# A change to a kernel

A Trainium2 kernel in raw Bass. Each change is traced through the code before it is run; then its result is given, and at the end why.

## The inputs

From the reference program:

~~~python
D_MODEL = 1024
BATCH = 1
SEQ = 1024
DEPTH = 1
EPS = 1e-6
POOL_WINDOWS = (2, 4, 8, 16)
POOL_GROUP = D_MODEL // 8
POOL_WIDTH = len(POOL_WINDOWS) * POOL_GROUP
DIL_PAIRS = ((128, 1), (512, 4), (2048, 16))
DIL_HEADS_PER_GROUP = 4
DIL_HEADS = len(DIL_PAIRS) * DIL_HEADS_PER_GROUP
DIL_HEAD_DIM = 64
DIL_QKV_WIDTH = DIL_HEADS * DIL_HEAD_DIM
DIL_OUT_WIDTH = DIL_HEADS_PER_GROUP * DIL_HEAD_DIM
REL_BUCKETS = 32
REL_MAX_DIST = 2048
SB_HEADS = 4
SB_HEAD_DIM = 128
SB_WIDTH = SB_HEADS * SB_HEAD_DIM
SB_BLOCK = 128
S5_WIDTH = D_MODEL // 2
S5_CH = 16
S5_GROUPS = S5_WIDTH // S5_CH
S5_STATE = 64
FFN_HIDDEN = ((8 * D_MODEL + 3 * 256 - 1) // (3 * 256)) * 256
N_BRANCHES = 4
IN_WIDTH = POOL_WIDTH + 3 * DIL_QKV_WIDTH + 3 * SB_WIDTH + S5_WIDTH
BRANCH_WIDTHS = (POOL_WIDTH, DIL_OUT_WIDTH, SB_WIDTH, S5_WIDTH)
BRANCH_WIDTH = sum(BRANCH_WIDTHS)
DN_HEAD_DIM = 128
DN_WIDTH = D_MODEL // 2
DN_HEADS = DN_WIDTH // DN_HEAD_DIM
SHORT_CONV = 4
GLA_VAL_DIM = 128
def setup_inputs(seed=0):
    out = dict(first_inputs(seed))
    for name, value in second_inputs(seed + 1).items():
        if name != "x":
            out[name + "_2"] = value
    return out
def setup_inputs(seed=0):
    import zlib
    import numpy as np
    out = dict(_drawn_inputs(seed))
    spreads = {}
    factors = {'pool_scale': 3.018,
     's5_a_re': 200.0,
     's5_a_im': 62.72,
     's5_log_dt': 64.0,
     's5_b_re': 64.0,
     's5_b_im': 64.0,
     's5_c_re': 64.0,
     's5_c_im': 64.0,
     'ffn_norm_g': 2.955}
    for name, (base, spread) in spreads.items():
        noise = np.random.default_rng([zlib.crc32(name.encode()), seed]).standard_normal(out[name].shape)
        drawn = base * np.exp(spread * noise) if base else spread * noise
        out[name] = jnp.asarray(drawn.astype(out[name].dtype))
    for name, factor in factors.items():
        out[name] = (out[name] * factor).astype(out[name].dtype)
    return out
~~~

## The kernel

This version passes the check below. Parts that the changes do not touch are left out, as marked.

~~~python
import math
import numpy as np
import concourse.bass as bass
from concourse import mybir
from concourse.alu_op_type import AluOpType as ALU
F32 = mybir.dt.float32
F32R = mybir.dt.float32r
I32 = mybir.dt.int32
ACT = mybir.ActivationFunctionType
AXX = mybir.AxisListType.X
T = 1024
NEG = -1.0e30
# ... lines 13 to 17 left out
DILS = (1, 4, 16)
HN_ = (0, 2, 1, 3)
# ... lines 20 to 34 left out
def shape_constants():
# ... lines 36 to 46 left out
    c["tpos"] = np.broadcast_to(np.arange(T, dtype=np.float32), (128, T))
    cnt = np.zeros((128, 4, 16), np.float32)
    for g, w in enumerate((2, 4, 8, 16)):
        cnt[:, g, :] = np.float32(1.0) / np.minimum(np.arange(16) + 1, w).astype(np.float32)
    c["cnt"] = cnt.reshape(128, 64)
    hot = np.zeros((32, 3, 384), np.float32)
    pen = np.full((128, 3, 384), NEG, np.float32)
    for g, d in enumerate(DILS):
        b = t5_buckets(d)
        for dist in range(129):
            hot[b[dist], g, dist + 127] = 1.0
            pen[:, g, dist + 127] = 0.0
    c["hot"] = np.concatenate([hot.reshape(32, 1152), np.zeros((96, 1152), np.float32)])
# ... lines 60 to 65 stand in the diff
EARLY_DIL = ((1, 2), (1, 4))
EARLY_SB = ((2, 2), (2, 4), (2, 3), (2, 0))
RESIDENT = ((3, 0), (2, 0))
RAW = EARLY_SB[0:3]
EARLY = EARLY_S5 + EARLY_DIL + EARLY_SB
PROJ = [("small", 28)]
for _hp in range(2):
# ... lines 73 to 79 left out
    def tiles(name, fts, kt, k0=0):
        for ft in fts:
            plan.append((name, ft, k0, kt))
    def merge(b, kt, beside=()):
        for ft in range(9):
# ... lines 85 to 95 left out
    tiles("w_in", range(34, 38), 8)
# ... lines 97 to 99 left out
    tiles("w_in", range(0, 4), 8)
    merge(0, 4)
    tiles("w_in", [4, 5], 8)
    for g in range(3):
        tiles("w_in", [10 + 2 * g, 11 + 2 * g, 16 + 2 * g, 17 + 2 * g] + ([6 + 2 * g, 7 + 2 * g] if g < 2 else []), 8)
# ... lines 105 to 107 left out
        tiles("w_in", [22 + h, 26 + h, 30 + h], 8)
# ... lines 109 to 112 left out
    k0 = 0
# ... lines 114 to 121 left out
    k0 = 0
# ... lines 123 to 141 left out
TB = 4 * T
# ... lines 143 to 199 left out
    def give(self, kind, *which):
        return self.count(kind, which, 1)
    def land(self, kind, *which):
        return self.count(kind, which, 16)
    def at(self, kind, which):
        return SEMAPHORE.get(kind, kind), self.value[kind, which] if self.written else 0
class Counted:
    def then_inc(self, *a):
        return self
# ... lines 209 to 212 left out
    def copy(self, *a, **k):
        return self
    def dma_start(self, *a, **k):
        return self
    def matmul(self, *a, **k):
        return self
# ... lines 219 to 228 left out
    def tensor_copy(self, *a, **k):
        return self
    def tensor_reduce(self, *a, **k):
        return self
    def tensor_scalar(self, *a, **k):
        return self
    def tensor_tensor(self, *a, **k):
        return self
    def tensor_tensor_scan(self, *a, **k):
        return self
    def transpose(self, *a, **k):
        return self
# ... lines 241 to 243 left out
    def wait_ge(self, kind, *which):
        if (kind, which) == (self.own, (0,)):
            return
        name, value = self.signals.at(kind, which)
        if value > self.past.get(name, 0):
            self.e.wait_ge(self.signals.sems[name], value)
            self.past[name] = value
    def step(self):
        self.n += 1
        return self.signals.give(self.own, self.n)
# ... lines 254 to 256 left out
    def next_product(self, name, ft, k0=0):
# ... lines 258 to 264 left out
    def take(self, pe, ring, name, *until):
        p = ring[0]
        ring.append(ring.pop(0))
        for x in self.read_by.get(p, ()):
            pe.wait_ge(*x)
        self.read_by[p] = until
        self.place[name] = p
        return self.aps[p]
    def of(self, name):
        return self.aps[self.place[name]]
def build(nc, A, out, scr, spill, bsc, hid):
    from contextlib import ExitStack
    ctx = ExitStack()
    with ctx:
        sig = Signals(lambda kind: ctx.enter_context(nc.semaphore(kind)))
        give, land = sig.give, sig.land
        named = [0]
        def mem(name, addr, shape, dt=F32):
            named[0] += 1
            h = nc.alloc_sbuf_tensor_at(f"{name}_{named[0]}", list(shape), dt, offset=addr)
            return h[tuple(slice(None) for _ in shape)]
# ... lines 286 to 290 left out
        psum = Pairs(pairs)
# ... lines 292 to 294 left out
        ident = mem("ident", base + 1728, [128, 128])
        mod = mem("mod", base + 2240, [128, 48])
        cond = mem("cond", base + 2432, [128, 8])
        comb = mem("comb", base + 2496, [128, 64])
# ... lines 299 to 309 left out
        heap = base0 + 16 * TB
        y_at = heap + 8 * TB
        work_at = heap + 16 * TB
        Y = [mem("yhi", y_at, [128, 4, T], F32R), mem("ylo", y_at + 4 * TB, [128, 4, T], F32R)]
        merged = mem("merged", heap, [128, 8, T])
# ... lines 315 to 319 left out
        def load_weights(sp, i):
# ... lines 321 to 327 left out
            sp.e.dma_start(raws[i % RING][:, 0:kt, :], A[name][ft, :, k0:k0 + kt, :]).then_inc(*land(f"w_raw{i % RING}", i))
        def weights_hi(act, i):
# ... lines 330 to 333 left out
            act.e.copy(whis[place(i)][:, ks, :], raws[i % RING][:, ks, :]).then_inc(*give("w_hi", i))
        def weights_lo(dve, i):
            ks = used_part(i)
            dve.wait_ge("w_hi", i)
            dve.e.tensor_tensor(wlos[place(i)][:, ks, :], raws[i % RING][:, ks, :],
                                whis[place(i)][:, ks, :].bitcast(F32), ALU.subtract).then_inc(*give("w_lo", i))
        def begin_sp(sp, name, ft, k0=0):
# ... lines 341 to 344 left out
        def begin_act(act, name, ft, k0=0):
# ... lines 346 to 349 left out
        def begin_dve(dve, name, ft, k0=0):
            i = dve.next_product(name, ft, k0)
            if 1 <= i and i + 2 < len(PLAN):
                weights_lo(dve, i + 2)
            return i
        dense = [0, 1, 2]
        half = [slice(0, 512), slice(512, 1024)]
# ... lines 357 to 359 left out
        def half_steps(pe, i, ps, xs, hf, order=None, done=True, signal=None):
# ... lines 361 to 370 left out
        def product_steps(pe, ring, name, ft, xs, *until, k0=0, order=None):
            i = pe.next_product(name, ft, k0)
            s, kt = i % RING, PLAN[i][3]
            assert kt == len(xs)
            ps = psum.take(pe, ring, i, *until)
            pe.wait_ge("w_lo", i)
            ins = None
            for at, k in enumerate(order or range(kt)):
                hi, lo, ready = xs[k]
                pe.wait_ge(*ready)
                for n, (w, x) in enumerate(((whis, hi), (whis, lo), (wlos, hi))):
                    for h in range(2):
                        ins = pe.e.matmul(ps[:, h * 512:(h + 1) * 512], w[s][:, k, :], x[:, h * 512:(h + 1) * 512],
                                          start=(at == 0 and n == 0), stop=(at == kt - 1 and n == 2))
                if at == kt - 1:
                    ins.then_inc(*give("prod", i))
                yield
        def product(*args, **kw):
            for _ in product_steps(*args, **kw):
                pass
# ... lines 391 to 406 left out
        def hi_of(act, dst, src, *signal):
            act.e.copy(dst, src).then_inc(*give(*signal))
        def lo_of(dve, dst, src, hi, *signal):
            dve.e.tensor_tensor(dst, src, hi.bitcast(F32), ALU.subtract).then_inc(*give(*signal))
# ... lines 411 to 418 left out
        X = mem("x", heap, [128, 8, T])
# ... lines 420 to 443 left out
        def input_pe(pe):
# ... lines 445 to 451 left out
            steps = [half_steps(pe, i, ps, XNH, 0, done=False) for i, ps in first]
# ... lines 453 to 530 left out
        XNH = [(XH[0][:, k, :], XH[1][:, k, :], (("xn_lo", k, 0), ("xn_lo", k, 1))) for k in range(8)]
        XN = [(hi, lo, ready[1]) for hi, lo, ready in XNH]
# ... lines 533 to 554 left out
            def tt(o, a, b, op):
                dve.wait_ge(*dve.last)
                dve.e.tensor_tensor(o, a, b, op).then_inc(*dve.step())
# ... lines 558 to 679 left out
        for hf in range(2):
            turned = [(f"ut{hf}{fl}{x}", 1) for fl in range(2) for x in range(2)]
# ... lines 682 to 696 left out
        def beside_pe(pe):
# ... lines 698 to 701 left out
            steps = stream()
# ... lines 703 to 901 left out
        def s5_dve(dve):
# ... lines 903 to 905 left out
            for hf in range(2):
# ... lines 907 to 919 left out
                dve.e.scalar_tensor_tensor(flat4(y), flat4(y), -1.0, flat4(cltmp), ALU.mult, ALU.subtract).then_inc(*give("s5_cl", hf))
            dve.wait_ge("s5_cl", 1)
            dve.wait_ge("bsc")
            for hf in range(2):
# ... lines 924 to 936 left out
                dve.e.tensor_tensor(wr, wr, wt, ALU.subtract).then_inc(*give("s5_w", hf, 0))
# ... lines 938 to 958 left out
                S, Cc, P, Q, R = work
# ... lines 960 to 966 left out
                dve.e.tensor_tensor(Q, P, Q, ALU.subtract).then_inc(*give("s5_turn", hf, 0))
# ... lines 968 to 971 left out
                dve.e.tensor_tensor(R, P, R, ALU.subtract).then_inc(*give("s5_turn", hf, 1))
# ... lines 973 to 978 left out
                dve.e.tensor_tensor(R, S, bi, ALU.mult).then_inc(*dve.step())
# ... lines 980 to 982 left out
                dve.e.tensor_tensor(R, S, br, ALU.mult).then_inc(*give("s5_rot", hf))
# ... lines 984 to 997 left out
                dve.e.tensor_tensor(H[0][:, :, 1:128], v8(P)[:, :, 0:127], v8(R)[:, :, 0:127], ALU.subtract).then_inc(*give("s5_h", hf, 0))
                dve.e.tensor_tensor(H[1][:, :, 1:128], v8(Q)[:, :, 0:127], v8(S)[:, :, 0:127], ALU.add).then_inc(*give("s5_h", hf, 1))
# ... lines 1000 to 1025 left out
        def cond_sp(sp, j0):
            adr, _ = COND[j0]
            def load(i):
# ... lines 1029 to 1031 left out
                sp.e.dma_start(adr[i % 3], A["w_ada"][k, :, j * T:(j + 1) * T]).then_inc(*land(f"adr{i % 3}", j0, i))
# ... lines 1033 to 1101 left out
        def merge_act(act, b, clear, branch=None, done=None):
            def gate(ft):
# ... lines 1104 to 1110 left out
                if ft - 2 >= (1 if b == 3 else 0):
                    act.wait_ge("merged", b, ft - 2)
# ... lines 1113 to 1125 left out
        def merge_dve(dve, b, branch=None, beside=iter(()), done=None):
# ... lines 1127 to 1131 left out
            for ft in range(8):
# ... lines 1133 to 1139 left out
                dve.wait_ge("prod", i)
                dve.wait_ge(f"gate_in{ft % 2}" if (b, ft) in EARLY and (b, ft) not in RESIDENT + RAW else "gate", b, ft)
                if b == 3:
                    dve.e.tensor_tensor(merged[:, ft, :], psum.of(i), g, ALU.mult).then_inc(*give("merged", b, ft))
                else:
                    dve.e.tensor_tensor(g, psum.of(i), g, ALU.mult).then_inc(*give("br", b, ft))
                    dve.wait_ge("br", b, ft)
# ... lines 1147 to 1152 stand in the diff
                if done:
                    done(dve, ft)
            for _ in beside:
                pass
        def merge_sp(sp, b, clear, branch=None, beside=iter(())):
            def gate(ft):
                if (b, ft) not in EARLY:
                    begin_sp(sp, "w_gate", b * 8 + ft)
                elif (b, ft) not in RESIDENT:
                    if ft - 2 >= (1 if b == 3 else 0):
                        sp.wait_ge("merged", b, ft - 2)
# ... lines 1164 to 1166 left out
                    sp.e.dma_start(gate_buffer(b, ft), spill[:, 18 + 8 * b + ft, :]).then_inc(*land(f"gate_in{ft % 2}", b, ft))
# ... lines 1168 to 1183 left out
        def early_act(act, gates, into, clear):
            for n, (b, ft) in enumerate(gates):
# ... lines 1186 to 1190 left out
                if (b, ft) in RAW:
                    act.e.copy(into, psum.of(i)).then_inc(*give("gate_raw", b, ft))
# ... lines 1193 to 1200 left out
        def early_sp(sp, gates, into):
            for b, ft in gates:
# ... lines 1203 to 1205 left out
                if (b, ft) not in RESIDENT:
                    sp.wait_ge("gate_raw" if (b, ft) in RAW else "gate", b, ft)
                    sp.e.dma_start(spill[:, 18 + 8 * b + ft, :], into).then_inc(*land("gate_out", b, ft))
# ... lines 1209 to 1221 left out
        def pool_sp(sp):
            sp.wait_ge("merged", 3, 7)
            sp.wait_ge("mod", 1)
            sp.e.dma_start(cnt, A["c_cnt"]).then_inc(*land("c_cnt"))
            sp.e.dma_start(pw, A["pool_w"]).then_inc(*land("c_pw"))
# ... lines 1227 to 1242 left out
        def pool_act(act):
            act.wait_ge("merged", 3, 7)
            act.wait_ge("mod", 1)
            for g in range(4):
# ... lines 1247 to 1250 left out
                act.e.copy(psets[g % 2][0][:, PADW:], psum.of(i)).then_inc(*give("pool_u", g))
# ... lines 1252 to 1259 left out
        def pool_dve(dve):
            dve.wait_ge("merged", 3, 7)
# ... lines 1262 to 1265 left out
            for g in range(4):
# ... lines 1267 to 1285 left out
                dve.e.tensor_tensor(dst[:, PADW:], dst[:, PADW:], u[:, PADW:], ALU.subtract).then_inc(*give("pool_m", g, 2))
                if g >= 1:
                    pool_mix_dve(dve, g - 1)
        def pool_mix_dve(dve, g):
            src = window_tiles(g)[3]
            dve.wait_ge("yp_hi", g)
            lo_of(dve, Y[1][:, g, :], src[:, PADW:], Y[0][:, g, :], "yp_lo", g)
        def pool_rest_sp(sp):
            sp.wait_ge("yp_lo", 3)
        blkm = mem("blk", y_at, [128, 128])
        dbias = mem("dbias", y_at + 512, [128, 4, 256])
        Qs = [mem("Qs", y_at + 4608 + n * 8192, [128, 2, T]) for n in range(2)]
        K2 = mem("K2", y_at + 20992, [128, 2, T])
        Vf = mem("Vf", y_at + 29184, [128, 2, T])
        dil_gate = tile("dgate", y_at + 29184)
        Vt = mem("Vt", y_at + 37376, [128, 8, 256])
# ... lines 1302 to 1314 stand in the diff
            nb = 8 // dil
            return [(v[blk // nb, (blk % nb) * 128:(blk % nb) * 128 + 128, :], o)]
        def dil_stored(eng, u):
            for x in range(2 if u >= 16 else 1):
                eng.wait_ge(f"dil_st{u % 4}{x}", u)
        def dil_sp(sp):
            sp.wait_ge("merged", 0, 7)
            sp.wait_ge("mod", 3)
            sp.e.dma_start(blkm, A["c_blk"]).then_inc(*land("c_blk"))
            def queries(g):
# ... lines 1325 to 1327 left out
                        yield
            for g in range(3):
                sp.wait_ge("bsc")
                if g:
                    sp.wait_ge("dil_sb", 8 * g - 1)
                for n, h in enumerate(HN_):
                    src = bass.AP(tensor=bsc.tensor, offset=bsc.offset + (h * 3 + g) * 384, ap=[[1, 128], [1, 256]])
# ... lines 1335 to 1340 stand in the diff
                for i in range(11):
                    if i > 1:
                        next(side, None)
# ... lines 1344 to 1350 stand in the diff
                for _ in side:
                    pass
        def dil_pe(pe):
            side_ring, s_ring, t_ring, o_ring, k_rings = [2], [3], [1], [0], ([1], [0])
            def queries(ring, g):
                for n, ft in enumerate((4 + 2 * g, 5 + 2 * g)):
                    yield from product_steps(pe, ring, "w_in", ft, XN, ("dil_q", g, n))
            def scores(g, blk):
                u = 8 * g + blk
                W, k0 = dil_width(g, blk)
# ... lines 1361 to 1370 left out
            def values(g, blk):
# ... lines 1372 to 1375 left out
                for h in range(4):
                    pe.wait_ge("dil_e", u, h)
                    for k in range(W // 128):
                        c0 = 256 - W + 128 * k
                        ins = pe.e.transpose(tv[:, h, k, :], dS[u % 3][:, h, c0:c0 + 128], ident)
                ins.then_inc(*give("dil_t", u))
            def outs(g, blk):
                u = 8 * g + blk
                W, k0 = dil_width(g, blk)
                nk = W // 128
# ... lines 1386 to 1395 stand in the diff
                pe.wait_ge("dil_v", g, n)
                transposed(pe, ps, Vf[:, n, :], 8, "dil_vT", g, n)
            for g in range(3):
                if g == 0:
                    drive([queries(dense, 0)])
                for n in range(2):
                    product(pe, k_rings[n], "w_in", 10 + 2 * g + n, XN, ("dil_k", g, n))
                for n, ring in enumerate((side_ring, o_ring)):
                    product(pe, ring, "w_in", 16 + 2 * g + n, XN, ("dil_v", g, n))
                turned(g, 0)
                side = queries(side_ring, g + 1) if g < 2 else early_pe(pe, side_ring, EARLY_DIL)
# ... lines 1407 to 1422 left out
        def dil_act(act):
            def queries(g):
                for n, ft in enumerate((4 + 2 * g, 5 + 2 * g)):
# ... lines 1426 to 1431 left out
                    act.e.copy(Qs[g % 2][:, n, :].rearrange("p (r l) -> p l r", r=DILS[g]),
                               psum.of(i).rearrange("p (l r) -> p l r", r=DILS[g])).then_inc(*give("dil_q", g, n))
                    yield
            def scores(g, blk):
                u = 8 * g + blk
                W, k0 = dil_width(g, blk)
                S, O, st = dS[u % 3], dO[u % 4], dstat[u % 3]
                act.wait_ge("dil_m", u, 1)
                if u >= 4:
# ... lines 1441 to 1447 stand in the diff
                tv = psum.of(f"dilt{u}").rearrange("p (h k q) -> p h k q", h=4, k=2)
                act.wait_ge("dil_t", u)
                if u >= 2:
                    act.wait_ge("dil_o", u - 2)
                act.e.copy(dP[u % 2][:, :, 0:nk, :], tv[:, :, 0:nk, :]).then_inc(*give("dil_p", u))
            act.wait_ge("merged", 0, 7)
            act.wait_ge("mod", 3)
            for g in range(3):
                if g == 0:
                    drive([queries(0)])
                for n in range(4):
# ... lines 1459 to 1463 left out
                    act.e.copy(o, psum.of(i).rearrange("p (l r) -> p l r", r=DILS[g])).then_inc(*give("dil_k" if n < 2 else "dil_v", g, n % 2))
# ... lines 1465 to 1477 left out
        def dil_dve(dve):
            def queries(g):
# ... lines 1480 to 1483 left out
            def scores(g, blk):
                u = 8 * g + blk
                W, k0 = dil_width(g, blk)
                cs = slice(256 - W, 256)
                S, O, st = dS[u % 3], dO[u % 4], dstat[u % 3]
# ... lines 1489 to 1494 left out
                    dve.wait_ge(f"dbias{n}", g)
                dve.e.scalar_tensor_tensor(S[:, :, cs], s4[:, :, cs], 0.125, bv[:, :, cs], ALU.mult, ALU.add).then_inc(*give("dil_sb", u))
                dve.wait_ge("dil_sb", u)
                if g == 2:
                    dve.wait_ge("c_blk")
                    dve.e.tensor_tensor(S[:, :, cs], S[:, :, cs], blkm.unsqueeze(1).to_broadcast([128, 4, 128]), ALU.add).then_inc(*dve.step())
# ... lines 1501 to 1515 stand in the diff
                    dve.wait_ge("dil_o", 8 * g - 1)
                dve.e.tensor_copy(Vt[:, :, 128 * n:128 * n + 128], psum.of(f"dilv{g}{n}").rearrange("p (b f) -> p b f", b=8)).then_inc(*give("dil_vt", g, n))
            dve.wait_ge("ada_mm", 3)
            for g in range(3):
                if g == 0:
                    drive([queries(0)])
# ... lines 1522 to 1525 left out
                turned(g, 0)
                side = queries(g + 1) if g < 2 else early_dve(dve, EARLY_DIL)
                for i in range(11):
                    if i > 1:
                        next(side, None)
                        next(side, None)
                    if i < 8:
                        scores(g, i)
                    if i == 0:
                        turned(g, 1)
                    if 0 <= i - 3 < 8:
# ... lines 1537 to 1547 stand in the diff
        def low_query(dve, h, i):
            dve.e.scalar_tensor_tensor(sb_lows[h][0], psum.of(i), 128.0 ** -0.5, sb_qk[h % 2][0].bitcast(F32), ALU.mult, ALU.subtract).then_inc(*give("sb_ql", h))
        def combine_sp(sp, beside):
            for u in range(20, 24):
# ... lines 1552 to 1576 stand in the diff
        def combine_act(act):
            i = begin_act(act, "w_in", 22)
# ... lines 1579 to 1600 stand in the diff
            tt(dM, dM, m[2], ALU.max)
            dve.wait_ge(*dve.last)
            for g in range(3):
                dve.e.tensor_tensor(dE[:, g, :, :], m[g], dM, ALU.subtract).then_inc(*give("comb_e", g))
            dve.wait_ge("comb_x", 2)
            tt(dD, dE[:, 0, :, :], dn[0], ALU.mult)
            for g in (1, 2):
                tt(dD2, dE[:, g, :, :], dn[g], ALU.mult)
                tt(dD, dD, dD2, ALU.add)
# ... lines 1610 to 1636 stand in the diff
        negU = mem("negU", work_at + TB, [128, 128])
        negO = mem("negO", work_at + TB + 512, [128, 128])
        rU = mem("rU", work_at + TB + 1024, [128, 128], F32R)
        rO = mem("rO", work_at + TB + 1536, [128, 128], F32R)
        sb_qk = [sb_first[0:2], [tile("sbqk", work_at + 6144 + n * TB, F32R) for n in range(2)]]
        low_at = ((y_at + 6 * TB, work_at + 34816), (heap + 4 * TB, heap + 5 * TB), (heap + 6 * TB, heap + 7 * TB), (heap + 4 * TB, heap + 5 * TB))
        sb_lows = [[tile("sblow", at, F32R) for at in pair] for pair in low_at]
        sb_whole = [[tile("sbwhole", at) for at in pair] for pair in low_at]
        sbVt = mem("sbVt", work_at + 14336, [128, 8, 128])
        wk_at = [(work_at + 18432 + 4096 * n, work_at + 18432 + 4096 * n + 2048) for n in range(4)]
# ... lines 1647 to 1650 left out
        def sb_units():
            all_units = []
            for h in range(4):
                for qc in range(2):
                    nk = 4 * qc + 4
# ... lines 1656 to 1661 left out
        def sb_sp(sp):
            sp.wait_ge("merged", 1, 7)
            sp.wait_ge("mod", 5)
            sp.e.dma_start(negU, A["c_negU"]).then_inc(*land("c_negU"))
            for ft in range(4, 8):
                sp.e.dma_start(spill[:, ft - 4, :], merged[:, ft, :]).then_inc(*land(f"away{ft}", "mg"))
# ... lines 1668 to 1672 left out
            for ft in range(4, 8):
                sp.wait_ge(f"away{ft}", "mg")
                sp.e.dma_start(merged[:, ft, :], spill[:, ft - 4, :]).then_inc(*land(f"lane{ft}", "mg"))
        def sb_pe(pe):
            ring, zring, col, oring = [0], [2, 3, 4], [5], [6, 7]
            def scores(u):
                kb, cs = u["kb"], u["cs"]
# ... lines 1680 to 1683 left out
                pe.wait_ge("sb_ql", u["h"])
                pe.wait_ge("sb_kl", u["h"])
                pe.e.matmul(z[:, cs], kT[:, ks], qT[:, u["qs"]], start=True, stop=False)
                pe.e.matmul(z[:, cs], kT[:, ks], qlo[:, u["qs"]], start=False, stop=False)
                pe.e.matmul(z[:, cs], klo[:, ks], qT[:, u["qs"]], start=False, stop=True).then_inc(*give("sb_s", u["n"]))
            def weights(u):
                cs, n = u["cs"], u["n"]
# ... lines 1691 to 1697 left out
                if u["kb"] > 0:
                    c = bank.take(pe, col, f"sbc{n}", ("sb_acc", n, 1))
                    pe.e.matmul(c[:, cs], rO, hi[:, cs], start=True, stop=False)
                    pe.e.matmul(c[:, cs], rO, lo[:, cs], start=False, stop=True).then_inc(*give("sb_e", n, 1))
            def values(u):
                kb, cs, n = u["kb"], u["cs"], u["n"]
# ... lines 1704 to 1707 left out
                pe.e.matmul(ob[:, cs], sbVt[:, kb, :], sbwk[n % 4][0][:, cs], start=u["first"], stop=(kb == 0),
                            skip_group_check=True).then_inc(*give("sb_o", n))
            def qkv(h):
                yield from product_steps(pe, ring, "w_in", 22 + h, XN, ("sb_qc", h))
                yield from product_steps(pe, ring, "w_in", 26 + h, XN, ("sb_kc", h))
                yield from product_steps(pe, ring, "w_in", 30 + h, XN, ("sb_v", h))
            for p in range(2, 8):
                bank.read_by[p] = [x for x in psum.read_by.get(p // 2, ())]
            def turned(h, x):
                ps = bank.take(pe, zring, f"sbvt{h}{x}", ("sb_vt", h, x))
                pe.wait_ge("sb_v", h) if h else pe.wait_ge("sb_q0", 2)
# ... lines 1719 to 1745 left out
        def sb_act(act):
            def scores(u):
                cs, n = u["cs"], u["n"]
# ... lines 1749 to 1752 left out
                act.e.activation(t1[:, cs], z[:, cs], ACT.Abs).then_inc(*act.step())
                act.wait_ge(*act.last)
                act.e.activation(t1[:, cs], t1[:, cs], ACT.Exp, scale=-1.0).then_inc(*act.step())
                act.wait_ge(*act.last)
                act.e.activation(t1[:, cs], t1[:, cs], ACT.Ln, bias=1.0).then_inc(*give("sb_l", n))
            def parts(u):
                cs, n = u["cs"], u["n"]
                _, t2, hi, _ = sbwk[n % 4]
                act.wait_ge("sb_masked" if u["ds"] else "sb_sp", n)
                act.e.copy(hi[:, cs], t2[:, cs]).then_inc(*give("sb_hi", n))
            def weights(u):
                cs, n = u["cs"], u["n"]
                t1, z = sbwk[n % 4][0], bank.of(f"sbz{n}")
                last_e = ("sb_e", n, 1 if u["kb"] > 0 else 0)
                if u["first"]:
                    act.wait_ge(*last_e)
                    act.e.activation(t1[:, cs], z[:, cs], ACT.Exp).then_inc(*give("sb_w", n))
                else:
                    act.wait_ge("sb_z", n)
                    act.e.activation(t1[:, cs], t1[:, cs], ACT.Exp).then_inc(*give("sb_w", n))
            def values(u):
                if u["kb"] == 0:
                    h, qc = u["h"], u["qc"]
                    act.wait_ge("sb_o", u["n"])
                    act.e.copy(Y[0][:, h, qc * 512:qc * 512 + 512], bank.of(f"sbo{h}{qc}")).then_inc(*give("ysb_hi", h, qc))
            def qkv(h):
                for name, ft, fn in (("sb_q", 22, None), ("sb_k", 26, None), ("sb_v", 30, None)):
# ... lines 1780 to 1790 left out
                    if name == "sb_q":
# ... lines 1792 to 1794 left out
                        else:
                            for ft in range(4, 8):
                                act.wait_ge(f"away{ft}", "mg")
                        act.e.mul(sb_whole[h][0], psum.of(i), 128.0 ** -0.5).then_inc(*give("sb_qc", h))
                    if name == "sb_v":
                        act.wait_ge("prod", i)
                        act.wait_ge("sb_vT", h - 1, 1)
                        act.e.copy(sbv, psum.of(i)).then_inc(*give("sb_v", h))
                    yield
            act.wait_ge("merged", 1, 7)
            act.wait_ge("mod", 5)
            act.wait_ge("c_negU")
            act.e.copy(rU, negU).then_inc(*give("sb_ones", 0))
            act.wait_ge("sb_mo")
            act.e.copy(rO, negO).then_inc(*give("sb_ones", 1))
# ... lines 1810 to 1844 left out
        def sb_dve(dve):
            def scores(u):
                cs, n = u["cs"], u["n"]
                t1, t2 = sbwk[n % 4][0:2]
                dve.wait_ge("sb_l", n)
                dve.e.scalar_tensor_tensor(t2[:, cs], bank.of(f"sbz{n}")[:, cs], 0.0, t1[:, cs], ALU.max, ALU.add).then_inc(*give("sb_sp", n))
            def parts(u):
                cs, n = u["cs"], u["n"]
                _, t2, hi, lo = sbwk[n % 4]
                dve.wait_ge("sb_hi", n)
                dve.e.tensor_tensor(lo[:, cs], t2[:, cs], hi[:, cs].bitcast(F32), ALU.subtract).then_inc(*give("sb_lo", n))
            def weights(u):
                cs, n = u["cs"], u["n"]
# ... lines 1858 to 1862 left out
                else:
# ... lines 1864 to 1866 left out
                    dve.e.tensor_tensor(t1[:, cs], z[:, cs], sbacc[:, cs], ALU.add).then_inc(*give("sb_z", n))
                if u["kb"] > 0:
# ... lines 1869 to 1872 left out
                    dve.e.tensor_tensor(sbacc[:, cs], sbacc[:, cs], bank.of(f"sbc{n}")[:, cs], ALU.add).then_inc(*give("sb_acc", n, 1))
# ... lines 1874 to 1898 left out
            dve.wait_ge("merged", 1, 7)
            dve.e.memset(negO, -1.0).then_inc(*give("sb_mo"))
            def turned(h):
# ... lines 1902 to 2432 left out
        def down_half(pe, f, ft, hf, hs, inside=None):
# ... lines 2434 to 2440 left out
            steps = half_steps(pe, i, ps, [(hi, lo, (ready, ready)) for hi, lo, ready in hs], hf, signal=again)
# ... lines 2442 to 2594 left out
        HX = [(hi, lo, ready[1]) for hi, lo, ready in HX1]
# ... lines 2596 to 2851 left out
        for kind, ft in PROJ:
# ... lines 2853 to 2870 left out
        GQ = [tile("gq", at_ft(4)), tile("gq", at_ft(0))]
        GK = [tile("gk", at_ft(5)), tile("gk", at_ft(1))]
# ... lines 2873 to 2877 left out
        GS = [mem("GS", at_heap(4), [128, 16, 128]) for _ in range(2)]
# ... lines 2879 to 3007 left out
        def gla_dve(dve, hp, step):
            b, tA, tB, bl = gb_[hp], gA[hp], gB[hp], gbl[hp]
            q, k, S = GQ[hp], GK[hp], GS[hp]
# ... lines 3011 to 3134 left out
        def proj_pe(pe):
# ... lines 3136 to 3172 left out
            for slot, (kind, ft) in enumerate(PROJ):
                gla_steps(pe, gla_pe, slot, ("st1",) if slot > 2 else ("gate",))
                if slot == 2:
                    steps = half_steps(pe, *first[2], HX1, 1)
# ... lines 3177 to 3181 left out
                elif slot in ST1_IN:
                    dense.append(dense.pop(0))
                    steps = product_steps(pe, dense, "w_in2", ft, HX, until[slot])
# ... lines 3185 to 3615 left out
        def chunk_pe(pe):
            rc = [banks[4 + h] for h in range(4)]
            for c in range(8):
                if c:
                    for h in range(4):
# ... lines 3621 to 3624 left out
                        pe.e.matmul(rc[h][:, 384:512], St_[h][c % 2], FT[h][0][:, chunk(c)], start=False, stop=False,
                                    skip_group_check=True).then_inc(*give("rc_k", c, h))
                yield
                for h in range(4):
# ... lines 3629 to 3639 left out
                    pe.e.matmul(rc[h][:, 128:256], Z[:, b, s], rb_[h] if c else VT[h][:, 0, :], start=(c == 0), stop=True,
                                skip_group_check=True).then_inc(*give("rc_v", c, h))
# ... lines 3642 to 3686 left out
                            dve.e.tensor_copy(Sn, p3).then_inc(*give("S", 1, h))
# ... lines 3688 to 3690 left out
                            dve.e.scalar_tensor_tensor(Sn, St_[h][c % 2], gl[:, c, h:h + 1], p3, ALU.mult, ALU.add).then_inc(*give("S", c + 1, h))
# ... lines 3692 to 3813 left out
        O_ORDER = (4, 5, 6, 7, 0, 1, 2, 3)
        OX = [(XH[0][:, k, :], XH[1][:, k, :], [("ox_lo", k, hf) if k < 4 else (f"away{k}", "back") for hf in range(2)]) for k in range(8)]
# ... lines 3816 to 3828 left out
        def o_pe(pe, begun):
# ... lines 3830 to 3837 left out
            for hf in range(2):
                for ft in range(0 if hf else 2, 8):
                    i, ps = opened(pe, dense, "w_o", ft, ("x1", ft, hf))
                    steps = half_steps(pe, i, ps, OX, hf, order=O_ORDER)
# ... lines 3842 to 4048 left out
        psum.read_by, psum.place = {}, {}
# ... lines 4050 to 4057 left out
def layouts(i):
# ... lines 4059 to 4087 left out
    st = lambda v: v.reshape(16, 128, 16)
# ... lines 4089 to 4104 left out
def kernel(**inputs):
# ... lines 4106 to 4109 left out
    A = {k: nc.dram_tensor("in_" + k, v.shape, F32, kind="ExternalInput").ap() for k, v in arrays.items()}
    out = nc.dram_tensor("out_0", (128, 8, T), F32, kind="ExternalOutput").ap()
    scr = nc.dram_tensor("scr", (3, T, 264), F32, kind="Internal").ap()
    spill = nc.dram_tensor("spill", (128, 50, T), F32, kind="Internal").ap()
# ... lines 4114 to 4119 left out
~~~

## The check

Each version is built for the chip and then run in the instruction-level simulator with its race detector on. The run must end, and the outputs must be finite and agree with the reference within bounds. A version can fail by a data race, a semaphore race, a deadlock, NaN or inf, wrong values, a read of memory that it has not written, or a refusal by the build. The simulator fills memory that was never written with NaN and refuses most reads of bytes that still belong to an earlier tile. The race detector takes semaphore waits and drains, with what follows from them, as order. Queue order serves between TensorE's matmuls and transposes, except in the row-tile case below; on another engine it does not order a compute instruction's write after an earlier compute instruction's read, whatever the distance. It also counts as data races, when nothing orders them, two engines on one PSUM bank and 32-partition quadrant, reads included; two matmuls from different row tiles of one tiling mode into one bank and quadrant; and two Pool instructions in which different Q7 cores both read or both write the same 16 partitions, the cores being counted from each operand's start partition. A wait on an engine's compute instruction covers its earlier compute instructions. Most reads of SBUF or PSUM bytes last written under another tensor's name are refused, padding included.

## Change 1, to the kernel above

~~~diff
--- before.py
+++ after.py
@@ -60,6 +60,11 @@
     c["pen"] = pen.reshape(128, 1152)[0:4]
     blk = np.where(i[:, None] // 64 == i[None, :] // 64, 0.0, NEG).astype(np.float32)
     c["blk"] = blk
+    sel = np.zeros((12, 6, 128), np.float32)
+    for g in range(3):
+        for n, h in enumerate(HN_):
+            sel[4 * g + n, 2 * g + h // 2, 64 * (h % 2):64 * (h % 2) + 64] = 1.0
+    c["sel"] = sel
     return {k: np.ascontiguousarray(v) for k, v in c.items()}
 CONST_SHAPES = {k: v.shape for k, v in shape_constants().items()}
 EARLY_S5 = ((3, 2), (3, 4), (3, 6), (0, 0), (0, 2), (0, 4), (0, 6), (1, 0), (1, 6), (2, 6), (3, 0))
@@ -1147,6 +1152,8 @@
                     dve.wait_ge("merged", BEFORE[b], ft)
                     if b == 2 and ft >= 4:
                         dve.wait_ge(f"lane{ft}", "mg")
+                    if b == 1 and ft >= 2:
+                        dve.wait_ge(f"lane{ft}", "dm")
                     dve.e.tensor_tensor(merged[:, ft, :], merged[:, ft, :], g, ALU.add).then_inc(*give("merged", b, ft))
                 next(beside, None)
                 next(beside, None)
@@ -1302,13 +1309,14 @@
         dS = [mem("dS", y_at + 45568 + n * TB, [128, 4, 256]) for n in range(3)]
         dP = [mem("dP", y_at + 57856 + n * TB, [128, 4, 2, 128]) for n in range(2)]
         dstat = [mem("dstat", y_at + 66048 + 64 * n, [128, 8]) for n in range(3)]
-        dO = [mem("dO", y_at + 66240 + 1088 * n, [128, 264]) for n in range(4)]
+        dO = [mem("dO", y_at + 66240 + 64 * n, [128, 8]) for n in range(4)]
+        OT = [mem("OT", heap + n * TB, [128, 2, T]) for n in (6, 2, 4)]
         def dil_width(g, blk):
             full = (g == 0 and blk > 0) or (g == 1 and blk % 2 == 1)
             return (256, (blk - 1) * 128) if full else (128, blk * 128)
         def dil_stores(g, blk):
             dil = DILS[g]
-            v = scr[g].rearrange("(l r) c -> r l c", r=dil)
+            v = scr[g].rearrange("(l r) c -> r l c", r=dil)[:, :, 0:8]
             o = dO[blk % 4]
             if g == 2:
                 return [(v[2 * blk + x], o[64 * x:64 * x + 64, :]) for x in range(2)]
@@ -1335,6 +1343,8 @@
                     sp.e.dma_start(dbias[:, n, :], src).then_inc(*land(f"dbias{n}", g))
                 if g == 0:
                     drive([queries(0)])
+                    for ft in range(2, 8):
+                        sp.e.dma_start(spill[:, 10 + ft, :], merged[:, ft, :]).then_inc(*land(f"away{ft}", "dm"))
                 for ft in (10 + 2 * g, 11 + 2 * g, 16 + 2 * g, 17 + 2 * g):
                     begin_sp(sp, "w_in", ft)
                 side = queries(g + 1) if g < 2 else early_sp(sp, EARLY_DIL, dil_gate)
@@ -1344,7 +1354,6 @@
                         next(side, None)
                     if i >= 3:
                         u = 8 * g + i - 3
-                        sp.wait_ge("dil_oc", u)
                         sp.wait_ge("dil_e", u, 3)
                         for x, (to, of) in enumerate(dil_stores(g, i - 3)):
                             sp.e.dma_start(to, of).then_inc(*land(f"dil_st{u % 4}{x}", u))
@@ -1386,10 +1395,12 @@
                 ps = psum.take(pe, o_ring, f"dilo{u}", ("dil_oc", u))
                 pe.wait_ge("dil_p", u)
                 pe.wait_ge("dil_vt", g, 1)
-                for n, h in enumerate(HN_):
+                for f in range(2):
                     for k in range(nk):
-                        ins = pe.e.matmul(ps[:, 64 * h:64 * h + 64], dP[u % 2][:, n, k, :], Vt[:, k0 // 128 + k, 64 * h:64 * h + 64],
-                                          start=(k == 0), stop=(k == nk - 1))
+                        for x in range(2):
+                            h = 2 * f + x
+                            ins = pe.e.matmul(ps[64 * x:64 * x + 64, 128 * f:128 * f + 128], Vt[:, k0 // 128 + k, 64 * h:64 * h + 64],
+                                              dP[u % 2][:, HN_.index(h), k, :], start=(k == 0), stop=(k == nk - 1), skip_group_check=True)
                 ins.then_inc(*give("dil_o", u))
             def turned(g, n):
                 ps = psum.take(pe, (t_ring, o_ring)[n], f"dilv{g}{n}", ("dil_vt", g, n))
@@ -1441,7 +1452,7 @@
                     dil_stored(act, u - 4)
                 for h in range(4):
                     act.e.activation(S[:, h, 256 - W:256], S[:, h, 256 - W:256], ACT.Exp, bias=st[:, h:h + 1],
-                                     accum_out=O[:, 260 + h:261 + h]).then_inc(*give("dil_e", u, h))
+                                     accum_out=O[:, 4 + h:5 + h]).then_inc(*give("dil_e", u, h))
             def values(g, blk):
                 u = 8 * g + blk
                 nk = dil_width(g, blk)[0] // 128
@@ -1501,15 +1512,17 @@
                     dve.wait_ge(*dve.last)
                 if u >= 4:
                     dil_stored(dve, u - 4)
-                dve.e.tensor_reduce(O[:, 256:260], S[:, :, cs], AXX, ALU.max).then_inc(*give("dil_m", u, 0))
+                dve.e.tensor_reduce(O[:, 0:4], S[:, :, cs], AXX, ALU.max).then_inc(*give("dil_m", u, 0))
                 dve.wait_ge("dil_m", u, 0)
                 if u >= 3:
                     dve.wait_ge("dil_e", u - 3, 3)
-                dve.e.tensor_scalar(st[:, 0:4], O[:, 256:260], -1.0, None, ALU.mult).then_inc(*give("dil_m", u, 1))
+                dve.e.tensor_scalar(st[:, 0:4], O[:, 0:4], -1.0, None, ALU.mult).then_inc(*give("dil_m", u, 1))
             def outs(g, blk):
                 u = 8 * g + blk
                 dve.wait_ge("dil_o", u)
-                dve.e.tensor_copy(dO[u % 4][:, 0:256], psum.of(f"dilo{u}")[:, 0:256]).then_inc(*give("dil_oc", u))
+                for ft in range(2, 8):
+                    dve.wait_ge(f"away{ft}", "dm")
+                dve.e.tensor_copy(OT[g][:, :, 128 * blk:128 * blk + 128], psum.of(f"dilo{u}")[:, 0:256].rearrange("p (f q) -> p f q", f=2)).then_inc(*give("dil_oc", u))
             def turned(g, n):
                 dve.wait_ge("dil_vT", g, n)
                 if g:
@@ -1537,11 +1550,16 @@
                         outs(g, i - 3)
                 for _ in side:
                     pass
-        dR = mem("dR", work_at + 2 * TB, [128, 3, 8, 264])
-        dM = mem("dM", work_at + 2 * TB + 25344, [128, 8, 4])
-        dE = mem("dE", work_at + 2 * TB + 25472, [128, 3, 8, 4])
-        dD = mem("dD", work_at + 2 * TB + 25856, [128, 8, 4])
-        dD2 = mem("dD2", work_at + 2 * TB + 25984, [128, 8, 4])
+        small_at = work_at + 7 * TB
+        dR = mem("dR", small_at, [128, 3, 8, 8])
+        dM = mem("dM", small_at + 768, [128, 8, 4])
+        dEa = mem("dE", small_at + 896, [128, 8, 12])
+        dE = dEa.rearrange("p a (g n) -> p g a n", g=3)
+        dD = mem("dD", small_at + 1280, [128, 8, 4])
+        dD2 = mem("dD2", small_at + 1408, [128, 8, 4])
+        sel_raw = mem("selraw", small_at + 1536, [12, 6, 128])
+        sel = mem("sel", work_at + 4 * TB, [12, 6, 128], F32R)
+        dW = [mem("dW", work_at + (2 + n) * TB, [12, T], F32R) for n in range(2)]
         SG[1] = [tile("sg", work_at + n * TB) for n in range(2)]
         sb_first = [tile("sbfirst", y_at + 3 * TB, F32R), tile("sbfirst", y_at + 7 * TB, F32R), tile("sbfirst", y_at + 2 * TB)]
         YDIL = [(Y[0][:, f, :], Y[1][:, f, :], ("yd_lo", f)) for f in range(2)]
@@ -1552,25 +1570,47 @@
                 dil_stored(sp, u)
             sp.wait_ge("dil_o", 23)
             for g in range(3):
-                sp.e.dma_start(dR[:, g, :, :], scr[g].rearrange("(a p) c -> p a c", p=128)).then_inc(*land(f"dR{g}"))
+                sp.e.dma_start(dR[:, g, :, :], scr[g].rearrange("(a p) c -> p a c", p=128)[:, :, 0:8]).then_inc(*land(f"dR{g}"))
+            sp.e.dma_start(sel_raw, A["c_sel"]).then_inc(*land("c_sel"))
             for ft in (22, 26, 30):
                 begin_sp(sp, "w_in", ft)
-            sp.wait_ge("yd_t", 1)
+            sp.wait_ge("dil_b", 1, 2)
+            sp.wait_ge("comb", 1)
+            for ft in range(2, 8):
+                sp.wait_ge(f"away{ft}", "dm")
+                if ft >= 6:
+                    sp.wait_ge("yd_lo", ft - 6)
+                sp.e.dma_start(merged[:, ft, :], spill[:, 10 + ft, :]).then_inc(*land(f"lane{ft}", "dm"))
             for _ in range(4):
                 next(beside)
         def combine_pe(pe, beside):
-            for n, ft in enumerate((22, 26)):
-                product(pe, dense, "w_in", ft, XN, (("sb_ql", "sb_kl")[n], 0))
-            steps = product_steps(pe, dense, "w_in", 30, XN, ("sb_q0", 2))
-            for _ in range(3):
+            product(pe, dense, "w_in", 22, XN, ("sb_ql", 0))
+            ps = psum.take(pe, [3], "dilw", ("dw_lo",))
+            pe.wait_ge("comb_w", 2)
+            for a in range(8):
+                ins = pe.e.transpose(ps[0:12, 128 * a:128 * a + 128], dEa[:, a, :], ident)
+            ins.then_inc(*give("yd_t", 0))
+            def weighted():
+                for f in range(2):
+                    for g in range(3):
+                        ps = psum.take(pe, ([3], [0])[(3 * f + g) % 2], f"dilw{f}{g}", ("dil_x", f, g))
+                        pe.wait_ge("dw_lo")
+                        pe.wait_ge("sel_r")
+                        for hf in range(2):
+                            for m in range(2):
+                                ins = pe.e.matmul(ps[:, half[hf]], sel[:, 2 * g + f, :], dW[m][:, half[hf]], start=(m == 0), stop=(m == 1))
+                        ins.then_inc(*give("dil_b", f, g))
+                        yield
+            weights = weighted()
+            steps = product_steps(pe, dense, "w_in", 26, XN, ("sb_kl", 0))
+            for n in range(8):
                 next(steps)
-            for f, ring in enumerate((dense[0:1], [3])):
-                ps = psum.take(pe, ring, f"yd{f}", ("yd_lo", f))
-                pe.wait_ge("comb", 1)
-                for a in range(8):
-                    ins = pe.e.transpose(ps[:, a * 128:(a + 1) * 128], dR[:, 0, a, 128 * f:128 * f + 128], ident)
-                ins.then_inc(*give("yd_t", f))
+                if n >= 2:
+                    next(weights, None)
             for _ in steps:
+                pass
+            product(pe, dense, "w_in", 30, XN, ("sb_q0", 2))
+            for _ in weights:
                 pass
             for _ in range(4):
                 next(beside)
@@ -1579,22 +1619,26 @@
             for g in range(3):
                 act.wait_ge("comb_e", g)
                 act.e.activation(dE[:, g, :, :], dE[:, g, :, :], ACT.Exp).then_inc(*give("comb_x", g))
+            act.wait_ge("c_sel")
+            act.e.copy(sel, sel_raw).then_inc(*give("sel_r"))
             act.wait_ge("prod", i)
             act.e.mul(sb_first[0], psum.of(i), 128.0 ** -0.5).then_inc(*give("sb_q0", 0))
+            act.wait_ge("yd_t", 0)
+            act.e.copy(dW[0], psum.of("dilw")[0:12, :]).then_inc(*give("dw_hi"))
             i = begin_act(act, "w_in", 26)
             act.wait_ge("prod", i)
             act.e.copy(sb_first[1], psum.of(i)).then_inc(*give("sb_q0", 1))
             i = begin_act(act, "w_in", 30)
             for f in range(2):
-                act.wait_ge("yd_t", f)
-                hi_of(act, Y[0][:, f, :], psum.of(f"yd{f}"), "yd_hi", f)
+                act.wait_ge("comb", f)
+                hi_of(act, Y[0][:, f, :], OT[0][:, f, :], "yd_hi", f)
             act.wait_ge("prod", i)
             act.e.copy(sb_first[2], psum.of(i)).then_inc(*give("sb_q0", 2))
         def combine_dve(dve, beside):
             queries = begin_dve(dve, "w_in", 22)
             ts, tt, stt, cp = s5_small(dve)
-            m = [dR[:, g, :, 256:260] for g in range(3)]
-            dn = [dR[:, g, :, 260:264] for g in range(3)]
+            m = [dR[:, g, :, 0:4] for g in range(3)]
+            dn = [dR[:, g, :, 4:8] for g in range(3)]
             for g in range(3):
                 dve.wait_ge(f"dR{g}")
             tt(dM, m[0], m[1], ALU.max)
@@ -1610,27 +1654,34 @@
             dve.wait_ge(*dve.last)
             dve.e.reciprocal(dD, dD).then_inc(*dve.step())
             for g in range(3):
-                if g == 1:
-                    keys = begin_dve(dve, "w_in", 26)
-                    dve.wait_ge("sb_q0", 0)
-                    low_query(dve, 0, queries)
-                tt(dE[:, g, :, :], dE[:, g, :, :], dD, ALU.mult)
                 dve.wait_ge(*dve.last)
-                for h in range(4):
-                    v = dR[:, g, :, 64 * h:64 * h + 64]
-                    dve.e.tensor_tensor(v, v, dE[:, g, :, HN_[h]:HN_[h] + 1].to_broadcast([128, 8, 64]), ALU.mult).then_inc(*dve.step())
-            y = dR[:, 0, :, 0:256]
-            dve.wait_ge(*dve.last)
-            dve.e.tensor_tensor(y, y, dR[:, 1, :, 0:256], ALU.add).then_inc(*give("comb", 0))
-            dve.wait_ge("comb", 0)
-            dve.e.tensor_tensor(y, y, dR[:, 2, :, 0:256], ALU.add).then_inc(*give("comb", 1))
-            begin_dve(dve, "w_in", 30)
+                dve.e.tensor_tensor(dE[:, g, :, :], dE[:, g, :, :], dD, ALU.mult).then_inc(*give("comb_w", g))
+            keys = begin_dve(dve, "w_in", 26)
+            dve.wait_ge("sb_q0", 0)
+            low_query(dve, 0, queries)
+            dve.wait_ge("dw_hi")
+            dve.e.tensor_tensor(dW[1], psum.of("dilw")[0:12, :], dW[0].bitcast(F32), ALU.subtract).then_inc(*give("dw_lo"))
+            for f in range(2):
+                turned = [OT[g][:, f, :].rearrange("p (r l) -> p l r", r=DILS[g]) for g in range(3)]
+                for g in range(3):
+                    dve.wait_ge("dil_b", f, g)
+                    w = psum.of(f"dilw{f}{g}").rearrange("p (l r) -> p l r", r=DILS[g])
+                    dve.e.tensor_tensor(turned[g], turned[g], w, ALU.mult).then_inc(*give("dil_x", f, g))
+                if f == 0:
+                    begin_dve(dve, "w_in", 30)
+                y = OT[0][:, f, :]
+                for g in (1, 2):
+                    dve.wait_ge("dil_x", f, 2)
+                    yv = y.rearrange("p (l r) -> p l r", r=DILS[g])
+                    if g == 2:
+                        dve.wait_ge("comb_y", f)
+                    dve.e.tensor_tensor(yv, yv, turned[g], ALU.add).then_inc(*give("comb_y" if g == 1 else "comb", f))
+            next(beside)
             dve.wait_ge("sb_q0", 1)
             lo_of(dve, sb_lows[0][1], psum.of(keys), sb_first[1], "sb_kl", 0)
-            next(beside)
             for f in range(2):
                 dve.wait_ge("yd_hi", f)
-                lo_of(dve, Y[1][:, f, :], psum.of(f"yd{f}"), Y[0][:, f, :], "yd_lo", f)
+                lo_of(dve, Y[1][:, f, :], OT[0][:, f, :], Y[0][:, f, :], "yd_lo", f)
             for _ in range(3):
                 next(beside)
         sbv = tile("sbv", work_at)
~~~

### Trace

1. Hunks in order.
   - The constant `sel` (12x6x128) is added.
   - Merge 1 gains a wait on `lane{ft}` "dm" for ft >= 2.
   - `dO` shrinks to [128, 8], `OT` is placed on heap tiles 2..7, and the scr stores are cut to 8 columns.
   - SP saves merged tiles 2..7 to spill rows 12..17.
   - SP drops its `dil_oc` wait.
   - The output matmul becomes `Vt` (stationary) by `dP`, in two column halves.
   - The accumulator and maximum columns move. `outs` copies into `OT`.
   - The combine buffers move, with new `sel_raw`, `sel` and `dW`.
   - Combine is rewritten on SP, PE, ACT and DVE.

2. Head order of `sel`. `HN_ = (0, 2, 1, 3)` is its own inverse. Row 4g+n selects head h = HN_[n], column block 2g + h//2, rows 64(h%2). PE uses `dP[..., HN_.index(h), ...]` and writes h = 2f+x to partitions 64x and columns 128f. `OT[g][:, f, ...]` therefore holds head 2f + p//64, which is what `sel[:, 2g+f, :]` spreads.

3. PSUM accumulation in `outs`. For f=0, the k=0 starts of x=0 and x=1 lie in quadrants 0-1 and 2-3. For f=1 the start clears bits over the whole bank, f=0's included. Is an open group lost? No: f is the outer loop, so f=0 has had its last k. By the Trainium skill's page on PSUM, `first_mm` clears bits, not data. Both x tiles contract over 128 rows, so there is no second row tile.

4. `OT` against `merged`. Each `OT` is 8192 B, and starts at heap tiles 6, 2 and 4, exactly tiles 2..7. SP waits for `("merged", 0, 7)` before the saves, and DVE waits for all six `away{ft}` before its first copy. Eight blocks of 128 fill 1024 columns in both f. The tile order (r l) agrees with `Qs`, and the later `p (r l) -> p l r` turns it to time.

5. The statistics store. Without `dil_oc`, does SP still see columns 0:4? `dil_e(u,3)` follows ACT's wait on `dil_m(u,1)`, which follows `dil_m(u,0)`. Columns 4:8 are ACT's own. Reuse at u+4 has `dil_stored` on both writers. Combine reads only columns 0:8 of scr, all stored.

6. New addresses, with work_at = y_at+32768.
   - `small_at` = y_at+61440. dR takes 768 B, dM 128, dE 384, dD 128, dD2 128, then sel_raw from +1536 to +4608, that is y_at+66048, where `dstat` begins.
   - Beneath lies `dP`, whose last reader is `dil_o` 23. SP waits for it before loading, and `sel_raw` follows on SP.
   - `sel` at y_at+49152 lies on `dS`, and `dW` at y_at+40960..49152 lies on `Vt` and `dS`. ACT writes `sel` after `c_sel`, hence after `dil_o` 23, and `dW[0]` after `yd_t`.
   - The low tile at work_at+34816 is beyond all of these.

7. Weights path. DVE multiplies dE by dD after waiting for the reciprocal and gives `comb_w`. PE waits for `comb_w` 2 and transposes [128, 12] into `ps[0:12, ...]`. ACT rounds to `dW[0]`, DVE writes the remainder to `dW[1]` after `dw_hi`, and PE waits for `dw_lo` and `sel_r`. Twelve F32R rows contract to 128 outputs, 512 columns a bank, m=0 starting and m=1 stopping. Every operand is legal, and the bytes are written under the names read.

8. Does PE's interleave hang? Unit (0,0) is emitted at n=2, (0,1) at 3, (0,2) at 4, (1,0) at 5, (1,1) at 6, (1,2) at 7. Pair 3 serves (0,0), (0,2), (1,1); pair 0 serves (0,1), (1,0), (1,2). The take for (1,1) at n=6 needs `dil_x(0,2)`, which DVE gives before `begin_dve(30)`. That begin needs ACT's `w_hi`, issued after `prod` of 26. `prod` of 26 comes with the eighth `next(steps)`, before unit (1,2) and its wait on `dil_x(1,0)`. No cycle.

9. Is pair 0 also the product's pair? Products 22, 26 and 30 rotate through `dense`. If 26 sat on pair 0, unit (0,1) would wait for `sb_kl`, which DVE gives only after all units: a hang. If 22 sits there, `sb_ql` is given before `dw_lo`. If 30 does, its take waits for `dil_x(1,2)`, reachable. The rotation at this point depends on lines left out, so this stays open, with nothing printed that shows the bad case.

10. DVE's `next(beside)` now precedes `yd_lo`, while SP waits for `yd_lo` 0 and 1 before its own `beside`. If that step is a begin, it needs w_hi of i30+3, so raw i30+3 must already be loaded by `begin_sp(30)`. The look-ahead lines of `begin_sp` are left out. A raw slot frees at `w_lo`, and DVE runs two ahead, so a load three ahead is natural. ACT's combine has no `yd_lo` wait. Only one DVE step is placed before `yd_lo`, which agrees with such a lead.

11. Final sums. Each in-place multiply waits for `dil_b(f,g)`. The addition waits for `dil_x(f,2)`, which covers the earlier two multiplies, and the g=2 addition waits for `comb_y`. ACT's `yd_hi` waits for `comb` f, and DVE's `lo_of` for `yd_hi`. DVE's own `OT` copies precede many completed DVE waits.

12. Reload of merged. Tiles 2..5 are written after `comb` 1, the last read of `OT[1]` and `OT[2]`. Tiles 6 and 7 wait for `yd_lo` 0 and 1, after both readers of `OT[0]`. Merge 1 waits for `lane{ft}` "dm" before reading. The later "mg" use of `away` and `lane` comes after `merged` 1,7, so no increments mix. Other users of spill rows 12..17 are not printed.

13. Weighing: no printed line gives a race, a stale read or a wrong value. The riskiest access is the reload over `OT`, closed by `sp.wait_ge("yd_lo", ft - 6)` and `comb` 1. What remains possible is a hang through pair 0 or the weight look-ahead, both on unseen lines. The forecast is a pass.

Verdict before the run: it passes the check (chance of passing: 73 in 100).

### Result

The version passed the check. It also gave the right result on a Trainium2 chip.

## Why change 1 passed

A near version failed with a data race:

~~~text
RaceCondition: Single-core race (core 0)
WRITE(merged_31_79) without proper synchronization with prior op READ(OT_135_183) which is DVE instruction #593, but this WRITE is only synchronized with DVE instructions through #591. The current op is SDMA packets on HWDGE queue of SP (qSPDynamicHW) engines 0,1,2,3,4,5,6,7,8,9,10,11,12,13,14,15 (#217 on engine 0).
Prior Instruction I-21796 : DVE TensorTensor wait:S[parts_hi]>=29 out=[dt.float32r@ylo_30_78_set:[[4096, 128], [1, 1024]]] in=[dt.float32@OT_135_183_set:[[2048, 128], [1, 1024]], dt.float32@yhi_29_77_set:[[4096, 128], [1, 1024]]] op=AluOpType.subtract  update:S[parts_lo]++1
[cut]
~~~

From that version to this one:

~~~diff
--- before.py
+++ after.py
@@ -1311,5 +1311,5 @@
         dstat = [mem("dstat", y_at + 66048 + 64 * n, [128, 8]) for n in range(3)]
         dO = [mem("dO", y_at + 66240 + 64 * n, [128, 8]) for n in range(4)]
-        OT = [mem("OT", heap + (2 + 2 * g) * TB, [128, 2, T]) for g in range(3)]
+        OT = [mem("OT", heap + n * TB, [128, 2, T]) for n in (6, 2, 4)]
         def dil_width(g, blk):
             full = (g == 0 and blk > 0) or (g == 1 and blk % 2 == 1)
@@ -1579,4 +1579,6 @@
             for ft in range(2, 8):
                 sp.wait_ge(f"away{ft}", "dm")
+                if ft >= 6:
+                    sp.wait_ge("yd_lo", ft - 6)
                 sp.e.dma_start(merged[:, ft, :], spill[:, 10 + ft, :]).then_inc(*land(f"lane{ft}", "dm"))
             for _ in range(4):
~~~

The riskiest place is the reload of `merged` over `OT`. `OT[0]` still has readers after `comb` 1: ACT's `hi_of(act, Y[0][:, f, :], OT[0][:, f, :], "yd_hi", f)` and DVE's `lo_of`, which gives `yd_lo`.

In the near version `OT[0]` began at heap tile 2, so it held tiles 2 and 3, the first two reloaded, and `sp.wait_ge("comb", 1)` was the last DVE event SP waited for. The message fits: a WRITE to `merged_31_79` on SP's queue was ordered with DVE only through #591, while #593, a subtract from `OT_135_183` into `ylo`, still read it. That is `lo_of` on `OT[0]`; which f, the message does not name, and #591 is likely the `comb` 1 addition.

Here `OT[0]` sits at tiles 6 and 7, reloaded last, each behind `sp.wait_ge("yd_lo", ft - 6)`. `yd_lo` f follows DVE's wait for `yd_hi` f, so it closes ACT's read as well. Tiles 2 to 5 hold `OT[1]` and `OT[2]`, last read by the additions that give `comb_y` 1 and `comb` 1; the second waits for the first, so SP's wait for `comb` 1 covers both.

The deciding rule, from the check and the message, is that a DMA write on SP's queue needs a semaphore path from every earlier compute instruction that reads those bytes. The version passed the simulator and the chip; no chip run of the near version is shown.

The trace in hindsight. Step 12 decided it: the reload of tiles 6 and 7 waits for `yd_lo` "after both readers of `OT[0]`", and the near version's message names the second of these, DVE's `lo_of`. No step's conclusion is false, but the "now" in step 10 misleads: `next(beside)` stood before `yd_lo` in the old code too. The change moved it ahead of the `sb_kl` subtract and made SP wait for `yd_lo` in place of `yd_t`.

Steps 8 to 10 rested on left-out lines: what ACT's begin issues, the rotation of `dense`, and SP's look-ahead. The pass settles that product 26 did not hang against unit (0,1) on pair 0, and that the DVE step before `yd_lo` did not hang on SP's wait. Step 12 also left the other users of spill rows 12 to 17 open; the pass shows no conflict there in the simulator.

To carry over. When a DMA restores bytes that were lent to a temporary, list every engine's last read of that temporary, the hi/lo split after the final sum included, and check that the DMA's queue waits for an event after each.
